# A change to a kernel

A Trainium2 kernel in raw Bass. Each change is traced through the code before it is run; then its result is given, and at the end why.

## The inputs

From the reference program:

~~~python
D_MODEL = 1024
BATCH = 1
SEQ = 256
DEPTH = 2
CHUNK = 128
A_GROUPS = 4
A_GROUP_DIM = 128
A_WIDTH = A_GROUPS * A_GROUP_DIM
B_HEADS = 4
B_HEAD_DIM = 128
B_WIDTH = B_HEADS * B_HEAD_DIM
B_ROT = B_HEAD_DIM // 4
IDX_HEADS = 4
IDX_DIM = 64
IDX_ROT = IDX_DIM // 4
TOPK_MAX = 256
Q_BLOCK = 128
C_WIDTH = 512
CONV_WIDTH = 3
N_BRANCH = 3
D_IN = 2 * A_WIDTH + 3 * B_WIDTH + IDX_HEADS * IDX_DIM + IDX_DIM + IDX_HEADS + 3 * C_WIDTH + N_BRANCH * D_MODEL
N_GROUPS = 4
EXP_PER_GROUP = 8
N_EXPERTS = N_GROUPS * EXP_PER_GROUP
TOP_K_EXP = 2
D_FF_EXPERT = 512
MOE_BLOCK = 128
ROPE_THETA = 500000.0
EPS = 1e-6
NEG = -1e30
kernel_name = "hybrid_gmlp_dsa_shortconv_hiermoe"
_drawn_inputs = setup_inputs
def setup_inputs(seed: int = 0) -> dict:
    key = jax.random.key(seed)
    ks = jax.random.split(key, 20)
    f32 = jnp.float32
    nrm = lambda k, shape, scale: jax.random.normal(k, shape, f32) * scale
    return {
        "x": nrm(ks[0], (BATCH, SEQ, D_MODEL), 1.0),
        "positions": jnp.broadcast_to(jnp.arange(SEQ, dtype=jnp.int32), (BATCH, SEQ)),
        "norm_mix_g": 1.0 + nrm(ks[1], (DEPTH, D_MODEL), 0.02),
        "norm_ffn_g": 1.0 + nrm(ks[2], (DEPTH, D_MODEL), 0.02),
        "norm_final_g": 1.0 + nrm(ks[3], (D_MODEL,), 0.02),
        "w_in": nrm(ks[4], (DEPTH, D_MODEL, D_IN), D_MODEL ** -0.5),
        "gmlp_ws": nrm(ks[5], (DEPTH, A_GROUPS, CHUNK, CHUNK), CHUNK ** -0.5),
        "gmlp_b": 1.0 + nrm(ks[6], (DEPTH, A_GROUPS, CHUNK), 0.02),
        "conv_w": nrm(ks[7], (DEPTH, CONV_WIDTH, C_WIDTH), CONV_WIDTH ** -0.5),
        "w_proj_a": nrm(ks[8], (DEPTH, A_WIDTH, D_MODEL), A_WIDTH ** -0.5),
        "w_proj_b": nrm(ks[9], (DEPTH, B_WIDTH, D_MODEL), B_WIDTH ** -0.5),
        "w_proj_c": nrm(ks[10], (DEPTH, C_WIDTH, D_MODEL), C_WIDTH ** -0.5),
        "w_out": nrm(ks[11], (DEPTH, D_MODEL, D_MODEL), D_MODEL ** -0.5),
        "router_group_w": nrm(ks[12], (DEPTH, D_MODEL, N_GROUPS), D_MODEL ** -0.5),
        "router_group_b": nrm(ks[13], (DEPTH, N_GROUPS), 0.01),
        "router_expert_w": nrm(ks[14], (DEPTH, D_MODEL, N_EXPERTS), D_MODEL ** -0.5),
        "router_expert_b": nrm(ks[15], (DEPTH, N_EXPERTS), 0.01),
        "expert_w_gate": nrm(ks[16], (DEPTH, N_EXPERTS, D_MODEL, D_FF_EXPERT), D_MODEL ** -0.5),
        "expert_w_up": nrm(ks[17], (DEPTH, N_EXPERTS, D_MODEL, D_FF_EXPERT), D_MODEL ** -0.5),
        "expert_w_down": nrm(ks[18], (DEPTH, N_EXPERTS, D_FF_EXPERT, D_MODEL), D_FF_EXPERT ** -0.5),
    }
def setup_inputs(seed=0):
    import zlib
    import numpy as np
    out = dict(_drawn_inputs(seed))
    spreads = {}
    factors = {'norm_final_g': 3.0, 'gmlp_b': 3.575, 'router_group_b': 6.879, 'router_expert_b': 5.078}
    for name, (base, spread) in spreads.items():
        noise = np.random.default_rng([zlib.crc32(name.encode()), seed]).standard_normal(out[name].shape)
        drawn = base * np.exp(spread * noise) if base else spread * noise
        out[name] = __import__('jax').numpy.asarray(drawn.astype(out[name].dtype))
    for name, factor in factors.items():
        out[name] = (out[name] * factor).astype(out[name].dtype)
    return out
~~~

## The kernel

This version passes the check below. Parts that the changes do not touch are left out, as marked.

~~~python
from contextlib import ExitStack
import numpy as np
import concourse.bass as bass
from concourse import mybir
P = 128
ALU = mybir.AluOpType
ACT = mybir.ActivationFunctionType
AX = mybir.AxisListType
F32 = mybir.dt.float32
F32R = mybir.dt.float32r
I32 = mybir.dt.int32
U32 = mybir.dt.uint32
# ... lines 13 to 21 left out
def build_trunk(nc, x_in, positions, norm_mix_g, norm_ffn_g, norm_final_g, w_in, gmlp_ws, gmlp_b, conv_w,
                w_proj_a, w_proj_b, w_proj_c, w_out, router_group_w, router_group_b,
                router_expert_w, router_expert_b, expert_w_gate, expert_w_up, expert_w_down, out):
    _, S, D = x_in.shape
    DEPTH, _, D_IN = w_in.shape
    NT = S // P
    KC = D // P
# ... lines 29 to 36 left out
    NE = router_expert_w.shape[2]
# ... lines 38 to 40 left out
    BLK = 64
    QB = P // BLK
    TURNED = P + 2 * 2 * QB
    MAIN_PAIRS = NE // QB
    OVER_BLOCKS = (2 * S) // BLK
    TAB_BLOCKS = OVER_BLOCKS + QB
    MAX_PAIRS = MAIN_PAIRS + OVER_BLOCKS // QB
    assert (S, D, NT, KC, FC) == (256, 1024, 2, 8, 4) and TOPK % 8 == 0 and TOPK <= P
# ... lines 49 to 52 left out
    C_U, C_VA = 0, WB
    C_Q, C_K, C_V = 2 * WB, 3 * WB, 4 * WB
    C_QI = 5 * WB
    N_IDX = IH * IDIM + IDIM + IH
    C_CB = C_QI + N_IDX
# ... lines 58 to 64 stand in the diff
    BRANCHES = (1, 2, 0)
    def gate_of(branch, half):
        return "gate", branch, half
    def proj_of(branch, half):
        return "proj", branch, half
# ... lines 70 to 75 left out
    RESULT = {step: n for n, step in enumerate(STEPS)}
# ... lines 77 to 84 left out
    USES += [(out_of(half), part) for part in range(2) for half in range(2)]
    USE = {use: i for i, use in enumerate(USES)}
    MIX_SLOTS = len(USES)
    HALF_USES = [i for i, (step, part) in enumerate(USES) if part == 0 and (token_major(step) or step in (out_of(0), out_of(1)))]
    PAIR_SLOTS = 6 * QB
    STAGES = 6
# ... lines 91 to 100 left out
    RAW_USES = [sum(1 for i in range(MIX_SLOTS) if raw_slot(i) == s) for s in range(SLOTS)]
    MAIN_SLOTS = MAIN_PAIRS * PAIR_SLOTS
    LOADS = [sum(1 for n in range(MAIN_SLOTS) if n % SLOTS == s) for s in range(SLOTS)]
    def pair_slot(i, p):
        return (i * PAIR_SLOTS + p) % SLOTS
    LAST = MAIN_PAIRS - 1
    OVER_SLOTS = [pair_slot(LAST, p) for p in range(PAIR_SLOTS)]
    assert len(set(OVER_SLOTS)) == PAIR_SLOTS
    def words_of(i):
        return 4 * N_IDX if USES[i][0] == G_QI else SLOT
    DVE_MIX = 121
    TRIG_READY = 11
    with ExitStack() as ctx:
        place = {}
        def sb(name, shape, dt=F32):
            place[name] = -(-nc.sbuf_base // 32) * 32, shape
            return ctx.enter_context(nc.sbuf_tensor(name, shape, dt))
        def rounded(name):
            offset, shape = place[name]
            return nc.alloc_sbuf_tensor_at(name + "_parts", shape, F32R, offset=offset)
        def psum(name):
            return ctx.enter_context(nc.psum_tensor(name, [P, 2, 512], F32))
# ... lines 123 to 136 stand in the diff
        ybT = sb("ybT", [P, HEADS, S], F32R)
        score_work = sb("score_work", [P, 2 * S])
        sel_mem = sb("sel_mem", [P, 2 * P], F32R)
        selT = sb("selT", [P, NT, P], F32R)[:, :, :]
        ident_w = sb("ident_w", [P, P + NT * 2 * QB], F32R)
        w_sum = sb("w_sum", [P, 2 * NT])
        slot_w = sb("slot_w", [P, 1])[:, :]
        gates = in_ring("gates", GATES_AT, 0, [P, 3, 4, S])
        tmp = in_ring("tmp", GATES_AT + 1, 1024, [P, 1024])
        share1 = in_ring("share1", MERGED_AT, 0, [P, 2048])
        early = [0]
        def early_tile(name, shape, dt=F32):
# ... lines 149 to 152 left out
            assert early[0] <= 3 * SLOT
            return in_ring(name, EARLY_AT, early[0] - words, shape, dt)
# ... lines 155 to 168 left out
        kT = xn[:, 1024:2048].rearrange("p (h s) -> p h s", h=HEADS)
        v_tok = gates[:, 0].rearrange("p m s -> p (m s)").rearrange("p (t n) -> p t n", t=NT)
        pT = gates[:, 1:3].rearrange("p g m s -> p (g m s)")[:, 0:3 * WB].rearrange(
            "p (k h q) -> p k h q", k=3, h=HEADS)
        ws_raw = gates[:, 2].rearrange("p m s -> p (m s)")[:, WB:2 * WB].rearrange("p (h s) -> p h s", h=HEADS)
# ... lines 174 to 180 stand in the diff
        xn_parts = rounded("xn")
        ya_high, yb_low = [xn_parts[:, i * 1024:(i + 1) * 1024].rearrange("p (c s) -> p c s", c=4) for i in range(2)]
        branch_high = (ya_high, ybT, rounded("rel"))
        branch_low = (rounded("uT"), yb_low, rounded("ycT"))
        xT = uT[:, :, :].rearrange("p h s -> p (h s)").rearrange("p (c n) -> p c n", c=KC)
        ybT_plain = nc.alloc_sbuf_tensor_at("ybT_plain", [P, 1024], F32, offset=place["ybT"][0])
# ... lines 187 to 198 stand in the diff
        before_r = sb("before_r", [P, P], F32R)
        ones_r = sb("ones_r", [P, P], F32R)
        causal = sb("causal", [P, S])
        iota = sb("iota", [P, NE])
        slots1 = sb("slots1", [P, BLK])
        thresholds = sb("thresholds", [P, S // BLK - 1])
        rows = sb("rows", [DEPTH * (KC + CONV * 4), P])
        cols = sb("cols", [P, DEPTH * (KC + CONV * 4)])
        g_mix = sb("g_mix", [P, KC])
        w_conv = sb("w_conv", [P, CONV * 4])
        g_ffn_all = sb("g_ffn_all", [P, DEPTH, KC])
        g_ffn = sb("g_ffn", [P, KC])
        rg_all = sb("rg_all", [P, DEPTH, KC, NG])
        re_all = sb("re_all", [P, DEPTH, KC, NE])
        rgb_all = sb("rgb_all", [P, DEPTH, NG])
        reb_all = sb("reb_all", [P, DEPTH, NE])
        r_w = sb("r_w", [P, KC, N_ROUTE])
# ... lines 216 to 245 left out
        NBL = NE + TAB_BLOCKS
        routing = ycT[:, :, :].rearrange("p m s -> p (m s)")
        taken = [0]
        def part(n):
            taken[0] += n
            return routing[:, taken[0] - n:taken[0]]
        elog = part(NT * NE).rearrange("p (t g e) -> p t g e", t=NT, g=NG)
        em = part(NT * NE).rearrange("p (t g e) -> p t g e", t=NT, g=NG)
        oh0 = part(NT * NE).rearrange("p (t e) -> p t e", t=NT)
# ... lines 255 to 266 stand in the diff
        spare = sb("spare", [P, 1])
        npair = sb("npair", [P, OVER_BLOCKS // QB])
        pairs_f = sb("pairs_f", [P, 1])
        pairs_i = sb("pairs_i", [P, DEPTH + 1], I32)
        over_e = sb("over_e", [P, TAB_BLOCKS])
        over_prev = sb("over_prev", [P, TAB_BLOCKS])
        over_i = sb("over_i", [P, TAB_BLOCKS], I32)
        over_r = sb("over_r", [P, TAB_BLOCKS])
        bidx = sb("bidx", [P, TAB_BLOCKS])
        landed = [sem(f"landed{s}") for s in range(SLOTS)]
# ... lines 277 to 288 left out
        pair_freed = sem("pair_freed")
# ... lines 290 to 299 left out
        ybT_ps = sem("ybT_ps")
        wsT_ps = sem("wsT_ps")
        vm_ps = sem("vm_ps")
        route_ps = sem("route_ps")
        rank_ps = sem("rank_ps")
# ... lines 305 to 311 stand in the diff
        hT_act = sem("hT_act")
        high_act = sem("high_act")
        branch_act = sem("branch_act")
        merged_act = sem("merged_act")
        merged_ps = sem("merged_ps")
# ... lines 317 to 330 left out
        y_act = sem("y_act")
# ... lines 332 to 363 left out
        y_dve = sem("y_dve")
        x_added = sem("x_added")
# ... lines 366 to 384 left out
        def sync_program(sp):
            with nc.allow_non_contiguous_dma(reason="256 positions"):
                sp.dma_start(pos_i[:, :], positions.rearrange("a (t p) -> p (a t)", p=P)).then_inc(pos_landed, 16)
            for t in range(NT):
                sp.dma_start(x[:, t, :], x_in[0, t * P:(t + 1) * P, :]).then_inc(x_landed, 16)
            sp.dma_start(rows[0:DEPTH * KC, :], norm_mix_g.rearrange("l (c p) -> (l c) p", p=P)).then_inc(rows_landed, 16)
            sp.dma_start(rows[DEPTH * KC:, :], conv_w.rearrange("l k (c p) -> (l k c) p", p=P)).then_inc(rows_landed, 16)
            for l in range(DEPTH):
                over = over_next if l else 0
                done = over + l * MAIN_PAIRS
                def load(src, s, words, done_sem):
# ... lines 396 to 398 left out
                    sp.dma_start(dst, src).then_inc(done_sem, 16)
                def load_mix(i):
                    if i >= RAWS:
                        wait_used(sp, l, i - RAWS)
                    elif l:
                        sp.wait_ge(pair_freed, ((l - 1) * MAIN_PAIRS + LAST - 1) * STAGES
# ... lines 405 to 418 left out
                def load_part(p, experts, s):
                    k, j = p // QB, p % QB
                    e = experts[j]
                    if k < 4:
                        w = (expert_w_gate, expert_w_up)[k % 2]
                        src = w.rearrange("l e (p c) n -> (l e) p (c n)", c=KC)[
                            bass.ds(e, 1), :, SLOT * (k // 2):SLOT * (k // 2 + 1)]
                    else:
                        src = expert_w_down.rearrange("l e (p c) n -> (l e) p (c n)", c=FC)[
                            bass.ds(e, 1), :, SLOT * (k - 4):SLOT * (k - 3)]
                    load(src.rearrange("e p n -> (e p) n"), s, SLOT, landed[s])
                def load_main(n):
                    i, p = n // PAIR_SLOTS, n % PAIR_SLOTS
                    load_part(p, [l * NE + i * QB + j for j in range(QB)], n % SLOTS)
                def load_ahead(s):
                    if l:
                        sp.wait_ge(pair_freed, done * STAGES)
                    load_main(s)
                for i in range(MIX_SLOTS):
                    load_mix(i)
                    if USES[i] == (G_K, 0) and l:
                        sp.wait_ge(pair_freed, done * STAGES)
                    if USES[i] == (G_CX, 0):
                        sp.dma_start(ws_raw[:, :, :], gmlp_ws.rearrange("l g t s -> l t g s")[
                            l:l + 1].rearrange("l t g s -> t (l g) s")).then_inc(ws_landed, 16)
                        sp.dma_start(bs_all[:, :], gmlp_b.rearrange("l g t -> l (g t)")[
# ... lines 445 to 447 left out
                    if USES[i][1] == 0 and USES[i][0] in [gate_of(b, 1) for b in BRANCHES]:
                        if USES[i][0][1] == BRANCHES[0]:
                            sp.wait_ge(yaT_done, l + 1)
                            sp.wait_ge(pT_ps, l * 2 + 2)
                            sp.wait_ge(dve_out, l * len(on_dve) + 1 + on_dve.index(G_CB))
                        load_ahead(EARLY_AT + BRANCHES.index(USES[i][0][1]))
                def load_raw(i):
                    wait_used(sp, l, i)
                    load_main(raw_slot(i))
                def load_high(i):
                    wait_used(sp, l, i)
                    load_main(high_slot(i))
                load_raw(MIX_SLOTS - 6)
                sp.wait_ge(merged_done, l * 2 + 2)
                load_main(GATES_AT)
                load_main(GATES_AT + 1)
                load_raw(MIX_SLOTS - 5)
                sp.wait_ge(merged_ps, l * 2 + 2)
                load_main(MERGED_AT)
# ... lines 467 to 472 stand in the diff
                        sp.wait_ge(pair_freed, (done + i) * STAGES + p // QB + 1)
                        alone(sp)
                    load_main(n)
                sp.wait_ge(pairs_known, l + 2)
                sp.wait_ge(over_known, l + 1)
                alone(sp)
                over_next = sp.value_load(pairs_i[0:1, bass.ds(l + 1, 1)], min_val=0, max_val=(l + 1) * OVER_BLOCKS // QB)
                end = over_next + (l + 1) * MAIN_PAIRS
                with sp.If(over_next > over):
                    with sp.Fori(0, nc.s_assert_within(over_next - over, 0, OVER_BLOCKS // QB)) as i:
                        experts = [sp.value_load(over_i[0:1, bass.ds(i * QB + j, 1)], min_val=0, max_val=NE - 1)
                                   for j in range(QB)]
                        for p in range(PAIR_SLOTS):
                            if p % QB == 0:
# ... lines 487 to 493 stand in the diff
                sp.dma_start(out[0, t * P:(t + 1) * P, :], xn[:, t * D:(t + 1) * D]).then_inc(out_stored, 16)
            sp.wait_ge(out_stored, 16 * NT)
        def router_loads(act):
            with nc.allow_non_contiguous_dma(reason="a few gains"):
                act.dma_start(g_ffn_all[:, :, :], norm_ffn_g.rearrange("l (p c) -> p l c", c=KC)).then_inc(router_landed, 16)
                act.dma_start(rg_all[:, :, :, :].rearrange("p l c n -> p l (c n)"),
                              router_group_w.rearrange("l (p c) n -> p l (c n)", c=KC)).then_inc(router_landed, 16)
                act.dma_start(re_all[:, :, :, :].rearrange("p l c n -> p l (c n)"),
                              router_expert_w.rearrange("l (p c) n -> p l (c n)", c=KC)).then_inc(router_landed, 16)
                act.dma_start(rgb_all[:, :, :].rearrange("p l n -> p (l n)"),
                              router_group_b.rearrange("(a l) n -> a (l n)", a=1).to_broadcast([P, DEPTH * NG])).then_inc(router_landed, 16)
                act.dma_start(reb_all[:, :, :].rearrange("p l n -> p (l n)"),
                              router_expert_b.rearrange("(a l) n -> a (l n)", a=1).to_broadcast([P, DEPTH * NE])).then_inc(router_landed, 16)
        def pool_program(pool):
# ... lines 508 to 517 left out
            gp.iota(slots1[:, :], pattern=[[1, BLK]], base=1, channel_multiplier=0, allow_small_or_imprecise_dtypes=True)
            gp.iota(iota[:, :], pattern=[[1, NE]], base=0, channel_multiplier=0, allow_small_or_imprecise_dtypes=True)
            gp.iota(bidx[:, :], pattern=[[1, TAB_BLOCKS]], base=0, channel_multiplier=0, allow_small_or_imprecise_dtypes=True)
            gp.iota(thresholds[:, :], pattern=[[BLK, S // BLK - 1]], base=BLK, channel_multiplier=0, allow_small_or_imprecise_dtypes=True)
# ... lines 522 to 528 left out
            for l in range(DEPTH):
# ... lines 530 to 533 left out
        def scalar_program(act):
# ... lines 535 to 541 left out
            for l in range(DEPTH):
                over = over_next if l else 0
                start = over + l * MAIN_PAIRS
                def even_bank(ps, b, dst, gain):
# ... lines 546 to 549 left out
                def mixing_norm():
                    sqrt_table()
                    act.wait_ge(x_landed, 16 * NT)
                    act.wait_ge(x_added, start * 2 + 1)
                    sc.activation(xn[:, 0:D], x[:, 0, :], ACT.Square, accum_out=ss[:, 0:1]).then_inc(ss_act, 1)
# ... lines 555 to 557 left out
                    sc.activation(xn[:, 0:D], x[:, 0, :], ACT.Copy, scale=rstd[:, 0:1]).then_inc(xn_act, 1)
# ... lines 559 to 563 left out
                def router_norm():
                    sqrt_table()
                    act.wait_ge(dve_out, (l + 1) * len(on_dve))
                    sc.activation(xn[:, 0:D], x[:, 0, :], ACT.Square, accum_out=ss[:, 0:1]).then_inc(ss_act, 1)
# ... lines 568 to 578 left out
                def high(*uses):
                    for i in uses:
# ... lines 581 to 583 left out
                        sc.activation(high_and_low(i)[0], mix_slot(i), ACT.Copy).then_inc(high_act, 1)
# ... lines 585 to 587 left out
                def merged_part(half):
                    act.wait_ge(merged_ps, l * 2 + half + 1)
                    sc.activation(merged_high[:, 4 * half:4 * half + 4, :].rearrange("p (b c) s -> p b (c s)", b=2),
                                  (psC, psD)[half][:, :, :], ACT.Copy).then_inc(merged_act, 1)
# ... lines 592 to 596 left out
                ps = result(G_QI)
                sc.activation(idx[:, :, 0:320], ps[:, :, 0:320], ACT.Copy)
                sc.activation(idx[:, :, 384:388], ps[:, :, 320:324], ACT.Copy).then_inc(act_out, 1)
                high(*unit_slots(2))
                sc.activation(q_tok, result(G_Q)[:, :, :], ACT.Copy).then_inc(act_out, 1)
                act.wait_ge(idxT_ps, l + 1)
                sc.activation(qiT[:, :, :], psC[:, 0, :].rearrange("p (a s) -> p a s", a=2), ACT.Copy)
                sc.activation(kiT[:, :], psC[:, 1, 0:S], ACT.Copy).then_inc(idxT_act, 1)
                high(*unit_slots(3))
                sc.activation(k_tok, result(G_K)[:, :, :], ACT.Copy).then_inc(act_out, 1)
# ... lines 607 to 612 left out
                for r in range(2):
                    ins = sc.activation(rel[:, r::2, :], psC[:, r, :].rearrange("p (a s) -> p a s", a=2), ACT.Relu, scale=IDX_SCALE)
                ins.then_inc(rel_act, 1)
                high(unit_slots(4)[1])
                sc.activation(v_tok, result(G_V)[:, :, :], ACT.Copy).then_inc(act_out, 1)
                high(*unit_slots(5))
                act.wait_ge(qT_ps, l + 1)
                sc.activation(qT.rearrange("p (b h) s -> p b (h s)", b=2), psD[:, :, :], ACT.Copy).then_inc(qT_act, 1)
# ... lines 621 to 623 left out
                sc.activation(kT.rearrange("p (b h) s -> p b (h s)", b=2), psC[:, :, :], ACT.Copy).then_inc(kT_act, 1)
# ... lines 625 to 627 left out
                for b, pr, nk in ((0, p0, P), (1, rel, S)):
# ... lines 629 to 637 left out
                sc.activation(pT[:, 0, :, :].rearrange("p h q -> p (h q)"), psD[:, 1, :], ACT.Copy)
                sc.activation(pT[:, 1:3, :, :].rearrange("p k h q -> p k (h q)"), psC[:, :, :], ACT.Copy).then_inc(pT_act, 1)
                high(*unit_slots(10))
                act.wait_ge(ybT_ps, l + 1)
                sc.activation(ybT[:, :, :].rearrange("p (b h) s -> p b (h s)", b=2), psD[:, :, :], ACT.Copy).then_inc(ybT_act, 1)
                act.wait_ge(wsT_ps, l + 1)
                sc.activation(wsT[:, :, :].rearrange("p h s -> p (h s)"), psC[:, 0, :], ACT.Copy).then_inc(wsT_act, 1)
                act.wait_ge(dve_out, l * len(on_dve) + 1 + on_dve.index(G_CB))
                sc.activation(branch_high[2][:, :, :], ycT[:, :, :], ACT.Copy).then_inc(branch_act, 1)
# ... lines 647 to 656 left out
                sc.activation(ya_high, uT[:, :, :], ACT.Copy).then_inc(branch_act, 1)
# ... lines 658 to 661 left out
                    gate(branch, 1)
                    high(*unit_slots(16 + i))
                merged_part(0)
                high(*unit_slots(19))
                merged_part(1)
# ... lines 667 to 673 stand in the diff
                        own = psD[o, 1, P + j:P + j + NT * (TURNED + 2 * QB)].rearrange("p (t n) -> p t n", t=NT)[:, :, 0:2 * QB:QB]
                        sc.activation(w_sum[o, :].rearrange("p (t h) -> p t h", t=NT), own, ACT.Copy, accum_out=slot_w[o, :])
                    sc.activation(selT, psD[:, 1, 0:NT * TURNED].rearrange("p (t n) -> p t n", t=NT)[:, :, 0:P],
                                  ACT.Copy).then_inc(selT_act, 1)
                    act.wait_ge(pair_freed, g * STAGES + 3)
                    sc.activation(silu, psB[:, 0, :], ACT.Silu).then_inc(silu_act, 1)
# ... lines 680 to 695 stand in the diff
            act.wait_ge(inv_dve, 3 * DEPTH + 1)
            sc.activation(rstd[:, :], inv[:, :], ACT.Sqrt).then_inc(root, 1)
        def vector_program(dve):
            v = nc.vector
            count = [0]
            def setup(ins):
# ... lines 702 to 706 left out
            v.memset(total[:, :], 0.0).then_inc(x_added, 1)
# ... lines 708 to 713 left out
            setup(v.tensor_scalar(ang[:, 1], ang[:, 2], 1.0 / TWO_PI, ROUND_MAGIC, ALU.mult, ALU.add))
            setup(v.tensor_scalar(ang[:, 1], ang[:, 1], ROUND_MAGIC, None, ALU.subtract))
            setup(v.scalar_tensor_tensor(ang[:, 2], ang[:, 1], -TWO_PI_HI, ang[:, 2], ALU.mult, ALU.add))
            setup(v.scalar_tensor_tensor(ang[:, 2], ang[:, 1], -TWO_PI_MID, ang[:, 2], ALU.mult, ALU.add))
            setup(v.scalar_tensor_tensor(ang[:, 2], ang[:, 1], -TWO_PI_LO, ang[:, 2], ALU.mult, ALU.add))
# ... lines 719 to 721 left out
            setup(v.tensor_scalar(ang[:, 1], ang[:, 1], -1.0, float(np.pi / 2), ALU.mult, ALU.add))
            assert count[0] == TRIG_READY
# ... lines 724 to 729 left out
            def variance(src, scale, step):
                step(v.tensor_scalar(var[:, :], src, scale, EPS, ALU.mult, ALU.add))
                v.reciprocal(inv[:, :], var[:, :]).then_inc(inv_dve, 1)
            def newton_step(n, step):
# ... lines 734 to 736 left out
                step(v.tensor_scalar(newton[:, :], newton[:, :], -0.5, 1.5, ALU.mult, ALU.add))
                return v.tensor_tensor(rstd[:, :], rstd[:, :], newton[:, :], ALU.mult)
            for l in range(DEPTH):
# ... lines 740 to 746 left out
                def low(*uses):
                    for i in uses:
                        dve.wait_ge(high_act, l * MIX_SLOTS + i + 1)
                        high_part, low_part = high_and_low(i)
                        v.tensor_tensor(low_part, mix_slot(i), high_part, ALU.subtract).then_inc(low_dve, 1)
                def parameters():
                    v.tensor_copy(g_mix[:, :], cols[:, bass.ds(l * KC, KC)]).then_inc(layer_cols, 1)
# ... lines 754 to 764 left out
                def mixing_norm():
# ... lines 766 to 768 left out
                    v.tensor_scalar(xn[:, D:2 * D], x[:, 1, :], rstd[:, 1:2], None, ALU.mult).then_inc(xn_dve, 1)
# ... lines 770 to 871 left out
                ps = result(G_CC)
                v.tensor_tensor(zz, ps[:, :, :].rearrange("p b (m s) -> p b m s", m=2), zz, ALU.mult).then_inc(dve_out, 1)
# ... lines 874 to 884 left out
                ps = result(G_CB)
# ... lines 886 to 889 left out
                v.tensor_tensor(yb_low.rearrange("p (b h) s -> p b (h s)", b=2), psD[:, :, :],
                                ybT[:, :, :].rearrange("p (b h) s -> p b (h s)", b=2), ALU.subtract).then_inc(branch_low_dve, 1)
                dve.wait_ge(branch_act, l * 2 + 1)
                v.tensor_tensor(branch_low[2][:, :, :], ycT[:, :, :], branch_high[2][:, :, :], ALU.subtract).then_inc(branch_low_dve, 1)
# ... lines 894 to 910 left out
                v.tensor_tensor(branch_low[0][:, :, :], uT[:, :, :], ya_high, ALU.subtract).then_inc(branch_low_dve, 1)
                low(*unit_slots(13))
                def merged_part(half):
                    dve.wait_ge(merged_act, l * 2 + half + 1)
                    v.tensor_tensor(merged_low[half].rearrange("p (b c) s -> p b (c s)", b=2), (psC, psD)[half][:, :, :],
                                    merged_high[:, 4 * half:4 * half + 4, :].rearrange("p (b c) s -> p b (c s)", b=2),
                                    ALU.subtract).then_inc(merged_low_dve, 1)
# ... lines 918 to 942 left out
                for half in range(2):
                    n = RESULT[out_of(half)]
                    dst = x[:, :, 512 * half:512 * half + 512]
                    v.tensor_tensor(dst, dst, result(n)[:, :, :], ALU.add).then_inc(dve_out, 1)
                dve.wait_ge(dve_out, (l + 1) * len(on_dve))
                router_norm()
                dve.wait_ge(route_ps, l + 1)
# ... lines 950 to 962 left out
                v.tensor_tensor(ex[:, :, 0:NG], glog[:, :, 0:NG], gtop[:, :, 0:1].to_broadcast([P, NT, NG]), ALU.subtract)
# ... lines 964 to 967 left out
                link(v.tensor_tensor(em[:, :, :, :].rearrange("p t g e -> p (t g) e"), elog[:, :, :, :].rearrange("p t g e -> p (t g) e"),
                                     gpen[:, :, :].rearrange("p t g -> p (t g)").unsqueeze(2).to_broadcast([P, NT * NG, EPG]),
                                     ALU.add), True)
# ... lines 971 to 976 left out
                v.tensor_tensor(ex[:, :, NG:NG + 1], etop[:, :, 1:2], etop[:, :, 0:1], ALU.subtract).then_inc(route_args, 1)
# ... lines 978 to 982 left out
                v.tensor_tensor(member[:, :, :], oh0[:, :, :], oh1[:, :, :], ALU.add).then_inc(members, 1)
                dve.wait_ge(route_exp, l + 1)
                link(v.tensor_reduce(gsum[:, :], ex[:, :, 0:NG], AX.X, ALU.add))
                link(v.scalar_tensor_tensor(tw[:, :, 1:2], ex[:, :, NG:NG + 1], 1.0, gsum[:, :].unsqueeze(2), ALU.add, ALU.mult))
# ... lines 987 to 990 left out
                v.tensor_tensor(wt_tab[:, :, 0:NE], oh0[:, :, :], oh1[:, :, :], ALU.add)
                def choose(i, g):
                    blk = i * QB
                    iota_b = slots1[:, :].unsqueeze(1).unsqueeze(1).to_broadcast([P, NT, QB, BLK])
                    v.tensor_tensor(sel, pos_tab[:, :, bass.ds(blk, QB)].unsqueeze(3).to_broadcast([P, NT, QB, BLK]),
# ... lines 996 to 1000 left out
                def weight_parts(cols):
                    link(v.tensor_copy(wt_parts[:, :, 0, cols], wt_tab[:, :, cols]))
                    link(v.tensor_tensor(wt_parts[:, :, 1, cols], wt_tab[:, :, cols], wt_parts[:, :, 0, cols], ALU.subtract))
                dve.wait_ge(rank_ps, l + 1)
                rk = psD[:, 0, 0:2 * NE].rearrange("p (t e) -> p t e", t=NT)
                link(v.scalar_tensor_tensor(pos_tab[:, :, 0:NE], rk, 1.0, member[:, :, :], ALU.add, ALU.mult))
                choose(0, start)
                weight_parts(slice(0, NE))
                choose_weights(0)
                def gathered(g):
                    for b in range(2):
# ... lines 1012 to 1022 stand in the diff
                    choose_weights(i + 1)
                def pair_rest(g, gather_next, beside_down=None):
                    dve.wait_ge(pair_freed, g * STAGES + 4)
                    dve.wait_ge(silu_act, g + 1)
                    v.scalar_tensor_tensor(hid, silu, slot_w, psB[:, 1, :], ALU.mult, ALU.mult).then_inc(hid_done, 1)
                    if gather_next:
# ... lines 1029 to 1037 stand in the diff
                                         thresholds[:, :].unsqueeze(1).to_broadcast([P, NE, nb]), ALU.is_gt))
                    link(v.tensor_reduce(cumA[:, 16:], beyond[:, :, :], AX.X, ALU.add))
                    link(v.tensor_reduce(total[:, :], cumA[:, 16:], AX.X, ALU.add))
                    link(v.tensor_scalar(npair[:, :], bidx[:, 0:OVER_BLOCKS:QB], total[:, 0:1], None, ALU.is_lt))
                    link(v.tensor_reduce(total[:, :], npair[:, :], AX.X, ALU.add))
                    link(v.scalar_tensor_tensor(pairs_f[:, :], total[:, :], 0.0, pairs_f[:, :], ALU.add, ALU.add))
                    v.tensor_copy(pairs_i[:, bass.ds(l + 1, 1)], pairs_f[:, :]).then_inc(pairs_known, 1)
                def overflow_experts():
                    src, dst = cumA, cumB
                    for s in (1, 2, 4, 8, 16):
                        link(v.tensor_tensor(dst[:, 16:], src[:, 16:], src[:, 16 - s:16 + NE - s], ALU.add))
                        src, dst = dst, src
                    cum = src[:, 16:].unsqueeze(1).to_broadcast([P, TAB_BLOCKS, NE])
                    link(v.tensor_tensor(over1, cum, bidx[:, :].unsqueeze(2).to_broadcast([P, TAB_BLOCKS, NE]), ALU.is_le))
                    v.tensor_reduce(over_e[:, :], over1, AX.X, ALU.add)
                    link(v.tensor_tensor(over2, over1, cum, ALU.mult))
                    link(v.tensor_reduce(over_prev[:, :], over2, AX.X, ALU.max))
                    link(v.tensor_tensor(over_prev[:, :], bidx[:, :], over_prev[:, :], ALU.subtract))
                    v.tensor_scalar(over_prev[:, :], over_prev[:, :], 1.0, float(BLK), ALU.add, ALU.mult)
                    v.tensor_scalar(over_i[:, :], over_e[:, :], float(NE - 1), None, ALU.min).then_inc(over_known, 1)
                def overflow_tables():
                    link(v.tensor_tensor(over1, iota[:, :].unsqueeze(1).to_broadcast([P, TAB_BLOCKS, NE]),
                                         over_e[:, :].unsqueeze(2).to_broadcast([P, TAB_BLOCKS, NE]), ALU.is_equal))
                    for t in range(NT):
                        link(v.tensor_tensor(over2, over1, pos_tab[:, t:t + 1, 0:NE].to_broadcast([P, TAB_BLOCKS, NE]), ALU.mult))
                        link(v.tensor_reduce(over_r[:, :], over2, AX.X, ALU.add))
                        v.tensor_tensor(pos_tab[:, t, NE:], over_r[:, :], over_prev[:, :], ALU.subtract)
                        link(v.tensor_tensor(over2, over1, wt_tab[:, t:t + 1, 0:NE].to_broadcast([P, TAB_BLOCKS, NE]), ALU.mult))
                        link(v.tensor_reduce(wt_tab[:, t, NE:], over2, AX.X, ALU.add))
# ... lines 1067 to 1079 left out
                end = over_next + (l + 1) * MAIN_PAIRS
# ... lines 1081 to 1085 left out
                add_rows(end - 1, last=True)
                dve.wait_ge(x_added, end * 2 + 1)
                assert linked[0] == DVE_MIX, f"DVE_MIX = {linked[0]}"
            link_n = [0]
            def last(ins):
# ... lines 1091 to 1094 left out
            dve.wait_ge(ss_act, 2 * DEPTH + 1)
# ... lines 1096 to 1101 left out
        def tensor_program(pe):
            te = nc.tensor
# ... lines 1104 to 1106 left out
            te.transpose(psD[:, 1, 0:n_rows], rows[:, :], ident[0:n_rows, 0:n_rows]).then_inc(cols_ps, 1)
            pe.wait_ge(setup_done, 1)
            for l in range(DEPTH):
# ... lines 1110 to 1115 left out
                def product(o, xs, ws, weights_stationary, start, stop):
                    for i, (a, b) in enumerate(TERMS):
                        first, second = (ws[b], xs[a]) if weights_stationary else (xs[a], ws[b])
# ... lines 1119 to 1130 left out
                def norm_transposes(which):
# ... lines 1132 to 1136 left out
                    for b in range(4):
                        ps = (psA, psB)[b // 2]
# ... lines 1139 to 1144 left out
                def group(step):
                    n = N_IDX if step == G_QI else WB
                    ps = (psA, psB)[RESULT[step] % 2]
# ... lines 1148 to 1182 left out
                def head_transposes(src, ps, ready, freed, done_sem):
# ... lines 1184 to 1240 left out
                head_transposes(k_tok, psC, k_roped, lambda: pe.wait_ge(rel_act, l * 2 + 2), kT_ps)
# ... lines 1242 to 1280 left out
                for part in range(2):
                    for half in range(2):
# ... lines 1283 to 1286 left out
                        if half == 0:
                            pe.wait_ge(merged_low_dve, l * 2 + part + 1)
                        for t in range(NT):
                            for c in range(4):
                                m = 4 * part + c
                                o = slice(t * P, (t + 1) * P)
                                ins = product((psA, psB)[n % 2][:, t, :], [merged_high[:, m, o], merged_low[part][:, c, o]],
                                              [wp[:, c, :] for wp in w], False, m == 0, m == KC - 1)
                        if part == 0:
                            ins.then_inc(half_used, 1)
                        if part == 0 and half == 0:
                            merged_transposes(1)
                        if part == 1:
                            ins.then_inc(mixed, 1)
                norm_transposes(1)
                for c in range(KC):
# ... lines 1303 to 1306 left out
                    for t in range(NT):
                        ins = te.matmul(psC[:, t, 0:N_ROUTE], hT[:, c, t * P:(t + 1) * P], r_w[:, c, :],
                                        start=c == 0, stop=c == KC - 1)
                ins.then_inc(route_ps, 1)
                spin(14)
                pe.wait_ge(members, l + 1)
                for o, w, t, start, stop in ((0, before_r, 0, True, True), (1, ones_r, 0, True, False), (1, before_r, 1, False, True),
                                             (2, ones_r, 0, True, False), (2, ones_r, 1, False, True)):
                    ins = te.matmul(psD[:, 0, o * NE:(o + 1) * NE], w[:, :], member[:, t, :], start=start, stop=stop)
                ins.then_inc(rank_ps, 1)
                def expert_arrived(i, p, tail):
                    s = OVER_SLOTS[p] if tail else pair_slot(i, p)
                    count = l * LOADS[s] + (LOADS[s] + i if tail else (i * PAIR_SLOTS + p) // SLOTS + 1)
# ... lines 1320 to 1323 left out
                def gather(b):
                    for c in range(4 * b, 4 * b + 4):
                        for t in range(NT):
                            o = t * D + c * P
                            ins = te.matmul(psA[:, b, (c % 4) * P:(c % 4 + 1) * P], xn[:, o:o + P],
                                            sel_plain[:, t, :], start=t == 0, stop=t == NT - 1)
                    ins.then_inc(gather_ps, 1)
                def gate_up(i, k, tail):
                    half, o = k // 2, k % 2
                    at = [expert_arrived(i, k * QB + j, tail) for j in range(QB)]
                    for c in range(4):
                        for j in range(QB):
                            w = slot(at[j], SLOT).rearrange("p (c n) -> p c n", c=4)
                            ins = te.matmul(psB[j * BLK:(j + 1) * BLK, o, :], xT[:, 4 * half + c, j * BLK:(j + 1) * BLK], w[:, c, :],
                                            start=half == 0 and c == 0, stop=half == 1 and c == 3)
                    ins.then_inc(pair_freed, 1)
                def down(i, k, tail):
                    at = [expert_arrived(i, (4 + k) * QB + j, tail) for j in range(QB)]
                    for c in range(2):
                        for n in range(2):
                            for j in range(QB):
                                w = slot(at[j], SLOT).rearrange("p (c n) -> p c n", c=2)
# ... lines 1346 to 1362 stand in the diff
                    pe.wait_ge(xT_done, g * 2 + 2)
                    if not first:
                        scatter(g - 1, 0)
                    gate_up(i, 1, tail)
                    if not first:
                        scatter(g - 1, 1)
                    pe.wait_ge(pair_w_ready, g + l + 1)
                    for t in range(NT):
                        ins = te.matmul(psD[:, 1, t * TURNED:(t + 1) * TURNED], sel[:, t].rearrange("p j n -> p (j n)"), ident_w[:, :],
                                        start=True, stop=True)
                    ins.then_inc(selT_ps, 1)
                    gate_up(i, 2, tail)
                    gate_up(i, 3, tail)
                    if gather_next:
                        pe.wait_ge(sel_ready, g + l + 2)
                        pe.wait_ge(x_added, g * 2 + 1)
                        gather(0)
                    pe.wait_ge(hid_done, g + 1)
                    for c in range(FC):
                        ins = te.transpose(psD[:, 0, c * P:(c + 1) * P], hid[:, c::FC], ident[:, :])
                    ins.then_inc(hidT_ps, 1)
                    if gather_next:
                        gather(1)
                    pe.wait_ge(hidT_act, g + 1)
                    for k in range(2):
                        down(i, k, tail)
# ... lines 1389 to 1392 left out
                for i in range(MAIN_PAIRS - 1):
                    pair(done + i, i, i == 0, i < LAST - 1)
# ... lines 1395 to 1397 left out
                end = over_next + (l + 1) * MAIN_PAIRS
                with pe.Fori(0, nc.s_assert_within(over_next - over + 1, 1, MAX_PAIRS - LAST)) as i:
                    g = done + LAST + i
                    pe.wait_ge(sel_ready, g + l + 1)
                    pe.wait_ge(x_added, g * 2 - 1)
# ... lines 1403 to 1410 stand in the diff
        @block.gpsimd
        def _(pool):
            pool_program(pool)
        @block.scalar
# ... lines 1415 to 1439 left out
~~~

## The check

Each version is built for the chip and then run in the instruction-level simulator with its race detector on. The run must end, and the outputs must be finite and agree with the reference within bounds. A version can fail by a data race, a semaphore race, a deadlock, NaN or inf, wrong values, a read of memory that it has not written, or a refusal by the build. The simulator fills memory that was never written with NaN and refuses most reads of bytes that still belong to an earlier tile.

## Change 1, to the kernel above

~~~diff
--- before.py
+++ after.py
@@ -58,7 +58,10 @@
     C_CC, C_CX = C_CB + WB, C_CB + 2 * WB
     C_GATE = C_CB + 3 * WB
     assert C_GATE + 3 * D == D_IN
-    SLOTS = 18
+    SLOTS = 20
+    RING_SLOTS = 18
+    HT_SLOT, LOW_SLOT = 18, 19
+    FINAL_AT = 12
     SLOT = 2048
     GROUPS = [C_QI, C_Q, C_K, C_V, C_VA, C_U, C_CX, C_CC, C_CB]
     G_QI, G_Q, G_K, G_V, G_VA, G_U, G_CX, G_CC, G_CB = range(9)
@@ -123,14 +126,15 @@
         def sem(name):
             return ctx.enter_context(nc.semaphore(name))
         psA, psB, psC, psD = psum("psA"), psum("psB"), psum("psC"), psum("psD")
-        ring = sb("ring", [P, SLOTS, SLOT])
+        ring = sb("ring", [P, RING_SLOTS, SLOT])
         ring_at = place["ring"][0]
         def in_ring(name, slot, words, shape, dt=F32):
             return nc.alloc_sbuf_tensor_at(name, shape, dt, offset=ring_at + 4 * (slot * SLOT + words))
+        hT = sb("hT", [P, KC, S])
+        low_mem = sb("low_mem", [P, 2048])
+        assert [place[name][0] for name in ("hT", "low_mem")] == [ring_at + 4 * SLOT * s for s in (HT_SLOT, LOW_SLOT)]
         x = sb("x", [P, NT, D])
         xn = sb("xn", [P, NT * D])
-        hT = sb("hT", [P, KC, S])
-        low_y = sb("low_y", [P, 2048])
         rel = sb("rel", [P, HEADS, S])
         uT = sb("uT", [P, HEADS, S])
         ycT = sb("ycT", [P, 4, S])
@@ -174,7 +178,7 @@
         ring_slots = [in_ring(f"slot{s}", s, 0, [P, SLOT]) for s in range(SLOTS)]
         slot_parts = {s: in_ring(f"parts{s}", s, 0, [P, SLOT], F32R)
                       for s in list(HIGH_AT) + list(range(RAW0, RAW0 + RAWS))}
-        low_parts = rounded("low_y")
+        low_parts = rounded("low_mem")
         hT_low = low_parts[:, :].rearrange("p (c s) -> p c s", c=KC)
         hT_high = rounded("hT")
         merged_high, merged_low = hT_high, (hT_low[:, 0:4, :], hT_low[:, 4:8, :])
@@ -187,12 +191,10 @@
         hidT = ybT_plain[:, 0:512].rearrange("p (c n) -> p c n", c=FC)
         hid = ybT_plain[:, 512:1024]
         silu = score_work[:, :]
-        y_high, y_low = [low_parts[:, i * 1024:(i + 1) * 1024].rearrange("p (n w) -> p n w", n=2) for i in range(2)]
+        y_main, y_final = [part[:, :, :].rearrange("p (a h) s -> p a (h s)", a=2) for part in (branch_high[2], branch_low[0])]
         sel = sel_mem[:, :].rearrange("p (t j n) -> p t j n", t=NT, j=QB)
         sel_plain = sel_mem[:, :].bitcast(F32).rearrange("p (t n) -> p t n", t=NT)
-        over1 = rel[:, 0:2].rearrange("p h s -> p (h s)")[:, 0:TAB_BLOCKS * NE].rearrange("p (b e) -> p b e", e=NE)
-        over2 = rel[:, 2:4].rearrange("p h s -> p (h s)")[:, 0:TAB_BLOCKS * NE].rearrange("p (b e) -> p b e", e=NE)
-        gfin = hT[:, :, :].rearrange("p c s -> p (c s)")[:, 0:D]
+        gfin = in_ring("gfin", FINAL_AT, 0, [P, D])[:, :]
         ident = sb("ident", [P, P])
         before = sb("before", [P, P])
         ones = sb("ones", [P, P])
@@ -255,12 +257,16 @@
         oh1 = part(NT * NE).rearrange("p (t e) -> p t e", t=NT)
         part(NT * NE)
         member = branch_low[2][:, :, :].rearrange("p m s -> p (m s)")[:, taken[0] - NT * NE:taken[0]].rearrange("p (t e) -> p t e", t=NT)
-        beyond = part(NE * (S // BLK - 1)).rearrange("p (e k) -> p e k", e=NE)
+        assert TAB_BLOCKS * NE <= taken[0]
+        over1 = routing[:, 0:TAB_BLOCKS * NE].rearrange("p (b e) -> p b e", e=NE)
         pos_tab = part(NT * NBL).rearrange("p (t b) -> p t b", t=NT)
         wt_tab = part(NT * NBL).rearrange("p (t b) -> p t b", t=NT)
         part(2 * NT * NBL)
         wt_parts = branch_low[2][:, :, :].rearrange("p m s -> p (m s)")[:, taken[0] - 2 * NT * NBL:taken[0]].rearrange(
             "p (t h b) -> p t h b", t=NT, h=2)
+        shared = part(max(NE * (S // BLK - 1), TAB_BLOCKS * NE))
+        beyond = shared[:, 0:NE * (S // BLK - 1)].rearrange("p (e k) -> p e k", e=NE)
+        over2 = shared[:, 0:TAB_BLOCKS * NE].rearrange("p (b e) -> p b e", e=NE)
         cumA = sb("cumA", [P, 16 + NE])
         cumB = sb("cumB", [P, 16 + NE])
         total = sb("total", [P, 1])
@@ -305,7 +311,7 @@
         gather_ps = sem("gather_ps")
         selT_ps = sem("selT_ps")
         hidT_ps = sem("hidT_ps")
-        scatter_ps = [sem(f"scatter_ps{t}") for t in range(NT)]
+        scatter_ps = [sem(f"scatter_ps{n}") for n in range(2)]
         ss_act = sem("ss_act")
         root = sem("root")
         xn_act = sem("xn_act")
@@ -467,6 +473,9 @@
                 for i in range(MIX_SLOTS - 4, MIX_SLOTS):
                     load_high(i)
                     load_raw(i)
+                load_main(LOW_SLOT)
+                sp.wait_ge(route_ps, l + 1)
+                load_main(HT_SLOT)
                 for n in range(SLOTS, MAIN_SLOTS):
                     i, p = (n - SLOTS) // PAIR_SLOTS, (n - SLOTS) % PAIR_SLOTS
                     if p % QB == 0:
@@ -487,7 +496,7 @@
                                 sp.wait_ge(pair_freed, (done + LAST + i) * STAGES + p // QB + 1)
                                 alone(sp)
                             load_part(p, [l * NE + e for e in experts], OVER_SLOTS[p])
-            sp.wait_ge(route_ps, DEPTH)
+            sp.wait_ge(pair_freed, (end - 1) * STAGES + 1)
             sp.dma_start(gfin, norm_final_g.rearrange("(a d) -> a d", a=1).to_broadcast([P, D])).then_inc(gfin_landed, 16)
             for t in range(NT):
                 sp.wait_ge(final_done, t + 1)
@@ -667,7 +676,12 @@
                 router_norm()
                 act.wait_ge(route_args, l + 1)
                 sc.activation(ex[:, :, :], ex[:, :, :], ACT.Exp).then_inc(route_exp, 1)
-                def pair(g):
+                def y_rounded(g, n, to):
+                    sc.activation(to[:, 0, :], psC[:, n, :], ACT.Copy).then_inc(y_act, 1)
+                def pair(g, first=False):
+                    if not first:
+                        act.wait_ge(scatter_ps[0], g)
+                        y_rounded(g - 1, 1, y_main)
                     act.wait_ge(selT_ps, g + 1)
                     for j in range(QB):
                         o = slice(j * BLK, (j + 1) * BLK)
@@ -680,16 +694,18 @@
                     act.wait_ge(hidT_ps, g + 1)
                     sc.activation(hidT.rearrange("p c n -> p (c n)"), psD[:, 0, :], ACT.Copy).then_inc(hidT_act, 1)
                     act.wait_ge(pair_freed, g * STAGES + STAGES)
-                    for n in range(2):
-                        sc.activation(y_high[:, n, :], psC[:, n, :], ACT.Copy).then_inc(y_act, 1)
+                    if not first:
+                        act.wait_ge(scatter_ps[1], g)
+                    y_rounded(g, 0, y_main)
                 for i in range(MAIN_PAIRS - 1):
-                    pair(start + i)
+                    pair(start + i, i == 0)
                 act.wait_ge(pairs_known, l + 2)
                 alone(act)
                 over_next = act.value_load(pairs_i[0:1, bass.ds(l + 1, 1)], min_val=0, max_val=(l + 1) * OVER_BLOCKS // QB)
                 end = over_next + (l + 1) * MAIN_PAIRS
                 with act.Fori(0, nc.s_assert_within(over_next - over + 1, 1, MAX_PAIRS - LAST)) as i:
                     pair(start + LAST + i)
+                y_rounded(end - 1, 1, y_final)
             sqrt_table()
             act.wait_ge(x_added, end * 2)
             sc.activation(xn[:, 0:D], x[:, 0, :], ACT.Square, accum_out=ss[:, 0:1]).then_inc(ss_act, 1)
@@ -1012,11 +1028,18 @@
                         dve.wait_ge(gather_ps, g * 2 + b + 1)
                         v.tensor_tensor(xT[:, 4 * b:4 * b + 4, :], psA[:, b, :].rearrange("p (c n) -> p c n", c=4),
                                               g_ffn[:, 4 * b:4 * b + 4].unsqueeze(2).to_broadcast([P, 4, P]), ALU.mult).then_inc(xT_done, 1)
+                def y_rest(g, n, to):
+                    dve.wait_ge(y_act, g * 2 + n + 1)
+                    v.tensor_tensor(to[:, 1, :], psC[:, n, :], to[:, 0, :], ALU.subtract).then_inc(y_dve, 1)
                 def add_rows(g, last=False):
-                    for t in range(NT):
-                        dve.wait_ge(scatter_ps[t], g + 1)
-                        v.tensor_tensor(x[:, t, :].rearrange("p (b n) -> p b n", b=2), x[:, t, :].rearrange("p (b n) -> p b n", b=2),
-                                        (psB if last and t else psA)[:, :, :], ALU.add).then_inc(x_added, 1)
+                    if last:
+                        y_rest(g, 1, y_final)
+                    for n in range(2):
+                        dve.wait_ge(scatter_ps[n], g + 1)
+                        to = x[:, :, n * 512:(n + 1) * 512]
+                        v.tensor_tensor(to, to, (psB if last and n else psA)[:, :, :], ALU.add).then_inc(x_added, 1)
+                        if n == 0 and not last:
+                            y_rest(g, 1, y_main)
                 def choose_next(i, g):
                     dve.wait_ge(selT_ps, g + 1)
                     choose(i + 1, g + 1)
@@ -1029,9 +1052,7 @@
                         gathered(g + 1)
                     if beside_down:
                         beside_down()
-                    for n in range(2):
-                        dve.wait_ge(y_act, g * 2 + n + 1)
-                        v.tensor_tensor(y_low[:, n, :], psC[:, n, :], y_high[:, n, :], ALU.subtract).then_inc(y_dve, 1)
+                    y_rest(g, 0, y_main)
                 def pair_count():
                     nb = S // BLK - 1
                     link(v.tensor_tensor(beyond[:, :, :], psD[:, 0, 2 * NE:3 * NE].unsqueeze(2).to_broadcast([P, NE, nb]),
@@ -1346,17 +1367,18 @@
                                 ins = te.matmul(psC[j * BLK:(j + 1) * BLK, n, :], hidT[:, 2 * k + c, j * BLK:(j + 1) * BLK],
                                                 w[:, c, n * 512:(n + 1) * 512], start=k == 0 and c == 0, stop=k == 1 and c == 1)
                     ins.then_inc(pair_freed, 1)
-                def scatter(g, t, last=False):
-                    ps = psB if last and t else psA
-                    if t == 0:
+                def scatter(g, n, last=False):
+                    ps = psB if last and n else psA
+                    y = y_final if last and n else y_main
+                    if n == 0:
                         pe.wait_ge(selT_act, g + 1)
-                        pe.wait_ge(y_dve, g * 2 + 2)
                     elif not last:
                         pe.wait_ge(x_added, g * 2 + 2)
-                    for n in range(2):
-                        te.matmul(ps[:, n, :], selT[:, t, :], y_high[:, n, :], start=True, stop=False)
-                        ins = te.matmul(ps[:, n, :], selT[:, t, :], y_low[:, n, :], start=False, stop=True)
-                    ins.then_inc(scatter_ps[t], 1)
+                    pe.wait_ge(y_dve, g * 2 + n + 1)
+                    for t in range(NT):
+                        te.matmul(ps[:, t, :], selT[:, t, :], y[:, 0, :], start=True, stop=False)
+                        ins = te.matmul(ps[:, t, :], selT[:, t, :], y[:, 1, :], start=False, stop=True)
+                    ins.then_inc(scatter_ps[n], 1)
                 def pair(g, i, first, gather_next, tail=False):
                     pe.wait_ge(xT_done, g * 2 + 1)
                     gate_up(i, 0, tail)
@@ -1403,8 +1425,8 @@
                     gather(0)
                     gather(1)
                     pair(g, i, False, False, tail=True)
-                for t in range(NT):
-                    scatter(end - 1, t, last=True)
+                for n in range(2):
+                    scatter(end - 1, n, last=True)
         @block.sync
         def _(sp):
             sync_program(sp)
~~~

### Trace

1. Hunks, in order.
   - `SLOTS` 18 to 20, with `RING_SLOTS`, `HT_SLOT` 18, `LOW_SLOT` 19 and `FINAL_AT` 12.
   - `ring` keeps 18 slots. `hT` and `low_mem` move directly behind it, with an assert on their addresses.
   - `low_parts` views `low_mem`.
   - `y_high`/`y_low` become `y_main` (the bytes of `rel`) and `y_final` (the bytes of `uT`). `over1`/`over2` leave `rel`, and `gfin` goes to ring slot 12.
   - `routing` carve-up: `over1` on words 0 to 319, `beyond` and `over2` shared.
   - `scatter_ps` is indexed by column half n.
   - The SP queue adds loads of slots 19 and 18, and the `gfin` load gets a new wait.
   - ACT: `y_rounded`, with half 1 deferred to the next pair.
   - DVE: `y_rest`, and `add_rows` works by column half.
   - PE: `scatter` works by column half, for the body and the final calls.

2. Space and addresses. Each slot is 2048 words, or 8192 bytes, so 18 slots are 147456 bytes, a multiple of 32. `hT` is 8·256 = 2048 words and `low_mem` is 2048 words, so they fall exactly at slots 18 and 19 and the assert holds. Only the order and name of existing buffers change, so growth is nil.

3. Routing words. `OVER_BLOCKS` = 512/64 = 8, `TAB_BLOCKS` = 10 and NE = 32, so `over1` needs 320 words. `elog`, `em`, `oh0`, `oh1` and the `member` part are 5·64 = 320, so the assert passes with equality. Then NBL = 42: `pos_tab` 84, `wt_tab` 84, `wt_parts` 168, giving 656. `shared` is max(96, 320) = 320, giving 976, within 1024 words of `ycT`. Does `over1` overwrite `member` while PE reads it? `pos_tab` is made after `dve.wait_ge(rank_ps, l + 1)`, by which time the rank matmuls are complete. The call site of `overflow_experts` is left out, but it needs `cumA` from `pair_count`, which reads the same rank result. `beyond` is consumed by a linked reduce before `over2` is first written.

4. Ring schedule. PAIR_SLOTS = 12 and MAIN_SLOTS = 192. Pair 0 uses slots 0 to 11, pair 1 uses 12 to 19 and 0 to 3, pair 14 starts at 168 and uses 8 to 19, and pair 15 starts at 180 and uses 0 to 11. So `OVER_SLOTS` stays 0 to 11. Load n = 20 waits for stage 1 of pair 0, which releases slot 0. The last, n = 191, has i = 14, p = 3, slot 11, held before by n = 171 (pair 14, p = 3), so the right stage is waited for.

5. Slot 19 is loaded after `load_high`/`load_raw` of the last mix use, whose waits cover the output products that read `merged_low`. Slot 18 waits for `route_ps`, which rides on the last matmul reading `hT`. Whether the router path touches `hT_low` lies in left-out lines; the printed router matmul reads only `hT` and `r_w`.

6. Does `gfin` in slot 12 overwrite a weight? Its last expert holder is pair 14 (n = 172). The wait `(end - 1) * STAGES + 1` is met after the first stage of the last pair, which is pair 15 or later. PE matmuls complete in program order per the Trainium skill's TensorE page, so pair 14 is done.

7. `y_main` reuse, pair 0 then pair 1. ACT writes half 0 and `y_act` = 1. DVE's `y_rest(0,0)` gives `y_dve` = 1. PE `scatter(0,0)` waits 1 and raises `scatter_ps[0]` to 1. ACT in pair 1 waits `scatter_ps[0]` at 1 before overwriting with half 1, `y_act` = 2. DVE adds half 0, runs `y_rest(0,1)`, `y_dve` = 2. `scatter(0,1)` waits for `x_added` 2 and `y_dve` 2. ACT then writes pair 1's half 0 only after `scatter_ps[1]` is 1. No cycle appears, and every overwrite is behind its reader. Pair 7: half 0 needs `scatter_ps[1]` at 7, reached by `scatter(6,1)`, so the counts agree.

8. Can `down` of pair g+1 overwrite psC bank 1 before half 1 of g is read? `scatter(g,1)` waits `y_dve` at 2g+2 and precedes that `down` on PE. This is closed by `pe.wait_ge(y_dve, g * 2 + n + 1)`.

9. The tail. `y_final` is the memory of `xT`. ACT writes it after `pair_freed` reached (end-1)·6+6, hence after the last `gate_up`, and no later gather refills `xT` in this layer. `scatter(end-1,0)` into psA needs the rows of end-2 added. It waits for `y_dve` 2(end-1)+1, which DVE raises in `pair_rest` of the last pair. The tail lines of the DVE loop are left out, so the position of `add_rows` there rests on them.

10. Operand shapes. `to = x[:, :, n*512:(n+1)*512]` is [P,2,512], matching psA or psB where bank t holds token tile t. `y[:, 0, :]` and `y[:, 1, :]` are 512-wide float32r operands, as before. One PSUM input per VectorE instruction is kept. Values agree.

11. Who waits for `x` by counting `x_added`? The meaning of an increment has changed. Before, increment t finished row tile t, all 1024 columns. Now increment n finishes columns 512n to 512n+511 of both tiles. `v.memset(total...)` gives the first count of 1, and pair g adds two, so after the last pair's n = 0 the value is 1 + 2(end-1) + 1 = 2·end, and after n = 1 it is 2·end + 1.

12. The readers follow. `mixing_norm` waits `start * 2 + 1`, which is both halves and complete. DVE itself waits `end * 2 + 1`. The gathers read `xn` and use the count only for psA. The final norm on ACT is unchanged:
    `act.wait_ge(x_added, end * 2)` then `sc.activation(xn[:, 0:D], x[:, 0, :], ACT.Square, accum_out=ss[:, 0:1])`.
    At 2·end only `x[:, :, 0:512]` is finished. The Square reads `x[:, 0, 0:1024]`, including columns 512 to 1023 that DVE's n = 1 add is still to write.

13. Does something else order them? Before this wait ACT has issued `y_rounded(end - 1, 1, y_final)`, which precedes the scatter of half 1, and `sqrt_table()`. The helper's body is left out, but it is shared with the norms that state their own `x_added` wait after it. DVE's second add waits only for `scatter_ps[1]`, a PE count, and nothing makes it precede ACT. With end = 32 and no overflow, ACT passes at 64 and the n = 1 add completes at 65. The two 1024-element instructions naturally overlap, and if the read came first the sum of squares would also be stale in its upper half.

14. The unchanged wait therefore lets an ACT read and a DVE write of `x[:, 0, 512:1024]` run unordered on every schedule of the final norm. The ring, PSUM and `y` protocols close on the printed lines. The race detector should report this before any comparison of outputs; wrong values would be the secondary symptom. The forecast is a data race in the final norm, with the left-out tail lines as the remaining uncertainty.

Verdict before the run: it fails with a data race (chance of passing: 5 in 100).

### Result

The version failed with a data race.

~~~text
RaceCondition: Single-core race (core 0)
READ(x) without proper synchronization with prior op WRITE(x) which is DVE instruction #832, but this READ is only synchronized with DVE instructions through #831.
Prior Instruction I-4604 : DVE TensorTensor wait:S[scatter_ps1]>=R[DVE_tmp_4599] out=[dt.float32@x_set+512:[[2048, 128], [1024, 2], [1, 512]]] in=[dt.float32@x_set+512:[[2048, 128], [1024, 2], [1, 512]], dt.float32@psB_set:[[1024, 128], [1, 1024]]] op=AluOpType.add  update:S[x_added]++1
Current Instruction I-2621 : ACT Activation wait:S[x_added]>=R[Activation_tmp_2618] out=[dt.float32@xn_set:[[2048, 128], [1, 1024]], dt.float32@ss_set:[[2, 128], [1, 1]]] in=[dt.float32@x_set:[[2048, 128], [1, 1024]], 0, 1, 0] func=ActivationFunctionType.Square  update:S[ss_act]++1
~~~

## Trying a fix

Steps 11 to 13 found this fault: ACT's Square waits for `x_added` at `end * 2`, which now marks only columns 0 to 511, while DVE instruction #832 still writes `x_set+512` from `psB`. The wait has to count the second column half as well, `end * 2 + 1`, as `mixing_norm` does.

~~~diff
--- before.py
+++ after.py
@@ -708,5 +708,5 @@
                 y_rounded(end - 1, 1, y_final)
             sqrt_table()
-            act.wait_ge(x_added, end * 2)
+            act.wait_ge(x_added, end * 2 + 1)
             sc.activation(xn[:, 0:D], x[:, 0, :], ACT.Square, accum_out=ss[:, 0:1]).then_inc(ss_act, 1)
             act.wait_ge(inv_dve, 3 * DEPTH + 1)
~~~

The last pair's second add raises `x_added` to `end * 2 + 1`, so the Square then reads a finished row. DVE needs `y_act` and `scatter_ps[1]` for that add, and ACT issues its last `y_rounded` before this wait, so no cycle arises. The remaining risk is a second fault hidden behind this one: the left-out final DVE lines, `gfin` in slot 12, or `y_final` in the tail. Chance of passing: 82 in 100.

The patched version passed the check.

The run confirms the fault and the count: the patched version passed in the simulator and was not run on a chip. The patch cures the race with no more order than the `Square` needs, because the second add writes its right-hand columns. It gives up the overlap of that `Square` with the last add. The printed lines show no other wait to mend. The risks named in the forecast did not appear, though no run tested the other hunks alone.

## Why change 1 failed

The rule is that a read of what another engine writes needs a wait met only after the last write has completed, here after the increment of the second add; it comes from the code and the message. Before the change, increment 2·end finished all of row tile 0, so the same wait was enough.

The Trainium skill's architecture page says engines run in parallel and synchronise only through semaphores, so a chip could read stale right-hand columns for the norm too (not run).

The trace in hindsight. The forecast before the run was right. Step 11 decided it ("Now increment n finishes columns 512n to 512n+511 of both tiles"), and step 12 matched it to the unchanged wait.

These counts hold when recounted: 320 + 84 + 84 + 168 + 320 = 976 words in step 3; slot 11 for n = 191 and n = 171 in step 4; 64 and 65 for end = 32 in step 13.

Steps 3, 5, 9 and 13 rested partly on left-out lines: the call site of `overflow_experts`, the router path, the DVE tail and the body of `sqrt_table`. Step 13 says too broadly that the norms sharing `sqrt_table` state their own `x_added` wait after it: `mixing_norm` does, but `router_norm` waits for `dve_out`. The verdict does not depend on that. The patched version changes only the wait, and the check found no fault in the ring, `y_main` or tail protocols. The message confirms that `sqrt_table` supplied no ordering against the second add.

To carry over. When a loop that increments a semaphore is re-sliced, say from row tiles to column halves, restate what each count guarantees. Then test every wait on that semaphore, unchanged lines outside the loop included, against everything that the instructions it guards read or overwrite.
